# A change to a kernel

A Trainium2 kernel in Tile. Each change is traced through the code before it is run; then its result is given, and at the end why.

## The inputs

From the reference program:

~~~python
D_MODEL = 1024
BATCH = 1
SEQ = 256
DEPTH = 2
PLE_DIM = 256
HEAD_DIM = 64
DIFF_HEADS = 4
DIFF_QK = 2 * HEAD_DIM
DIFF_V = 2 * HEAD_DIM
FOX_HEADS = 4
FOX_DIM = HEAD_DIM
RET_HEADS = 4
RET_DIM = HEAD_DIM
WA = DIFF_HEADS * DIFF_V
WB = FOX_HEADS * FOX_DIM
WC = RET_HEADS * RET_DIM
MIX_WIDTH = WA + WB + WC
IN_SIZES = (DIFF_HEADS * DIFF_QK, DIFF_HEADS * DIFF_QK, WA, WB, WB, WB, FOX_HEADS, WC, WC, WC, WC)
IN_COLS = sum(IN_SIZES)
Q_BLOCK = 128
RET_CHUNK = 128
RET_THETA = 10000.0
D_FF_DENSE = 2816
N_EXPERTS = 8
TOP_K = 2
D_FF_EXPERT = 3584
N_DENSE = (DEPTH + 1) // 2
N_MOE = DEPTH // 2
EPS = 1e-6
NEG_INF = -1e30
kernel_name = "hymba_diff_fox_retnet_moe_trunk"
_drawn_inputs = setup_inputs
def setup_inputs(seed: int = 0) -> dict:
    key = jax.random.key(seed)
    ks = jax.random.split(key, 26)
    f32 = jnp.float32
    def nrm(k, shape, scale):
        return jax.random.normal(k, shape, f32) * scale
    def gain(k, shape):
        return 1.0 + 0.05 * jax.random.normal(k, shape, f32)
    return {
        "x": nrm(ks[0], (BATCH, SEQ, D_MODEL), 1.0),
        "p": nrm(ks[1], (DEPTH, BATCH, SEQ, PLE_DIM), 1.0),
        "norm_mix": gain(ks[2], (DEPTH, D_MODEL)),
        "w_in": nrm(ks[3], (DEPTH, D_MODEL, IN_COLS), D_MODEL ** -0.5),
        "b_forget": 3.0 + 0.5 * jax.random.normal(ks[4], (DEPTH, FOX_HEADS), f32),
        "lambda_q1": nrm(ks[5], (DEPTH, HEAD_DIM), 0.1),
        "lambda_k1": nrm(ks[6], (DEPTH, HEAD_DIM), 0.1),
        "lambda_q2": nrm(ks[7], (DEPTH, HEAD_DIM), 0.1),
        "lambda_k2": nrm(ks[8], (DEPTH, HEAD_DIM), 0.1),
        "diff_subln": gain(ks[9], (DEPTH, DIFF_V)),
        "ret_gn": gain(ks[10], (DEPTH, WC)),
        "w_out": nrm(ks[11], (DEPTH, MIX_WIDTH, D_MODEL), MIX_WIDTH ** -0.5),
        "norm_ffn": gain(ks[12], (DEPTH, D_MODEL)),
        "dense_w_gate": nrm(ks[13], (N_DENSE, D_MODEL, D_FF_DENSE), D_MODEL ** -0.5),
        "dense_w_up": nrm(ks[14], (N_DENSE, D_MODEL, D_FF_DENSE), D_MODEL ** -0.5),
        "dense_w_down": nrm(ks[15], (N_DENSE, D_FF_DENSE, D_MODEL), D_FF_DENSE ** -0.5),
        "router": nrm(ks[16], (N_MOE, D_MODEL, N_EXPERTS), D_MODEL ** -0.5),
        "moe_w_gate": nrm(ks[17], (N_MOE, N_EXPERTS, D_MODEL, D_FF_EXPERT), D_MODEL ** -0.5),
        "moe_w_up": nrm(ks[18], (N_MOE, N_EXPERTS, D_MODEL, D_FF_EXPERT), D_MODEL ** -0.5),
        "moe_w_down": nrm(ks[19], (N_MOE, N_EXPERTS, D_FF_EXPERT, D_MODEL), D_FF_EXPERT ** -0.5),
        "ple_norm": gain(ks[20], (DEPTH, D_MODEL)),
        "ple_gate": nrm(ks[21], (DEPTH, D_MODEL, D_MODEL), D_MODEL ** -0.5),
        "ple_proj": nrm(ks[22], (DEPTH, PLE_DIM, D_MODEL), PLE_DIM ** -0.5),
        "final_norm": gain(ks[23], (D_MODEL,)),
    }
def setup_inputs(seed=0):
    import zlib
    import numpy as np
    out = dict(_drawn_inputs(seed))
    spreads = {}
    factors = {'ple_norm': 4.411}
    for name, (base, spread) in spreads.items():
        noise = np.random.default_rng([zlib.crc32(name.encode()), seed]).standard_normal(out[name].shape)
        drawn = base * np.exp(spread * noise) if base else spread * noise
        out[name] = __import__('jax').numpy.asarray(drawn.astype(out[name].dtype))
    for name, factor in factors.items():
        out[name] = (out[name] * factor).astype(out[name].dtype)
    return out
~~~

## The kernel

This version passes the check below. Parts that the changes do not touch are left out, as marked.

~~~python
import math
from contextlib import ExitStack
import numpy as np
import concourse.bass as bass
import concourse.tile as tile
from concourse import mybir
from concourse.bass import ds
from concourse._compat import with_exitstack
FT = mybir.dt.float32
FR = mybir.dt.float32r
I32 = mybir.dt.int32
AF = mybir.ActivationFunctionType
OP = mybir.AluOpType
PSUM = bass.MemoryType.PSUM
D = 1024
S = 256
NT = 2
KD = D // 128
DEPTH = 2
PLE = 256
FD = 2816
FE = 3584
NE = 8
CAP = 128
EPS = 1e-6
NEG = -1e30
QA, KA, VA, QB, KB, VB, FB, QC, KC, VC, GC, END = 0, 512, 1024, 1536, 1792, 2048, 2304, 2308, 2564, 2820, 3076, 3332
_WIDTHS = [("ident", 128), ("mask", 384), ("tri", 128), ("cos", 256), ("sin", 256), ("decay", 4 * 256),
           ("slots", 128), ("below", 64), ("crow", 3), ("experts", 8)]
_AT = {}
# ... lines 31 to 34 left out
NCONST = _n
WMAX = 8 * 260
def _constants():
    c = np.zeros((128, NCONST), np.float32)
    def put(name, a):
        lo, hi = _AT[name]
        c[:, lo:hi] = np.asarray(a, np.float64).reshape(128, hi - lo)
# ... lines 42 to 53 left out
        for w, sc in ((0, 1.0), (1, 0.125)):
# ... lines 55 to 76 left out
def hymba_trunk(ctx: ExitStack, tc: tile.TileContext, A: dict, out: bass.AP, stop=None, cap=CAP, dump=None):
    nc = tc.nc
    V, G, ACT, PE = nc.vector, nc.gpsimd, nc.scalar, nc.tensor
    pool = lambda name, bufs=1, **k: ctx.enter_context(tc.tile_pool(name=name, bufs=bufs, **k))
    scoped = lambda name, bufs=1, side="left": tc.tile_pool(name=name, bufs=bufs, side=side, reuse_waits="tile")
    cp = pool("consts")
    small = pool("small", 4)
    psum = pool("psum", 4, space=PSUM)
    gp = pool("gains", 1)
    def mmtile():
        return psum.tile([128, 512], FT, name="mm", tag="mm")
    def aux():
        return psum.tile([128, 512], FT, name="aux", tag="aux")
    h = cp.tile([128, NT, D], FT, name="h")
    ident = cp.tile([128, 128], FT, name="ident")
    mhalf = cp.tile([128, 8], FT, name="mhalf")
    G.memset(mhalf, -0.5)
    ones = cp.tile([128, 128], FT, name="ones")
    G.memset(ones, 1.0)
    C = {}
    def load(t, src):
        nc.sync.dma_start(t, src)
        return t
    def const(name, p):
        lo, hi = _AT[name]
        C[name] = load(p.tile([128, hi - lo], FT, name="c_" + name), A["consts"][:, lo:hi])
        return C[name]
    def bcast(row, n, p, name, **k):
        return load(p.tile([128, n], FT, name=name, **k),
                    bass.AP(tensor=row.tensor, offset=row.offset, ap=[[0, 128], [1, n]]))
    load(h[:, 0], A["x"][0, :128, :])
    gain_0 = bcast(A["norm_mix"][0], D, gp, "gain")
    load(ident, A["consts"][:, _AT["ident"][0]:_AT["ident"][1]])
    load(h[:, 1], A["x"][0, 128:, :])
    work = pool("work", 1)
    class Ring:
        def __init__(self, p, raw, parts):
            self.p, self.raw, self.parts = p, raw, parts
            self.more, self.n = None, 0
        def widen(self, p, raw):
            self.more, self.extra, self.n = p, raw, 0
        def unit(self, src, nk, n):
            p, bufs = self.p, self.raw
            if self.more is not None:
                at, all_ = self.n % (self.raw + self.extra), self.raw + self.extra
                if (at + 1) * self.extra // all_ > at * self.extra // all_:
                    p, bufs = self.more, self.extra
                self.n += 1
            r = p.tile([128, WMAX], FT, name="raw", tag="raw", bufs=bufs)
            v = r[:, :nk * n].rearrange("p (k n) -> p k n", k=nk)
            load(v, src.rearrange("(k p) n -> p k n", p=128))
            hi = self.p.tile([128, WMAX], FR, name="whi", tag="whi", bufs=self.parts)
            lo = self.p.tile([128, WMAX], FR, name="wlo", tag="wlo", bufs=self.parts)
            hv = hi[:, :nk * n].rearrange("p (k n) -> p k n", k=nk)
            lv = lo[:, :nk * n].rearrange("p (k n) -> p k n", k=nk)
            for k in (slice(0, nk // 2), slice(nk // 2, nk)):
                ACT.copy(hv[:, k], v[:, k])
                V.tensor_tensor(lv[:, k], v[:, k], hv[:, k].bitcast(FT), op=OP.subtract)
            return hv, lv
    def mm(o, a, b, start, stop):
        PE.matmul(o, a, b, start=start, stop=stop, skip_group_check=True)
    def tok_mm(o, x, ks, unit, n0, n, t, start, stop):
        xh, xl = x
        wh, wl = unit
        r = slice(t * 128, (t + 1) * 128)
        for j, k in enumerate(ks):
            mm(o, xh[:, k, r], wh[:, j, n0:n0 + n], start and j == 0, False)
            mm(o, xl[:, k, r], wh[:, j, n0:n0 + n], False, False)
        for j, k in enumerate(ks):
            mm(o, xh[:, k, r], wl[:, j, n0:n0 + n], False, stop and j == len(ks) - 1)
    def col_mm(o, x, ks, unit, c0, start, stop):
        xh, xl = x
        wh, wl = unit
        c = slice(c0, c0 + 128)
        for j, k in enumerate(ks):
            mm(o, wh[:, j, c], xh[:, k, :], start and j == 0, False)
            mm(o, wh[:, j, c], xl[:, k, :], False, False)
        for j, k in enumerate(ks):
            mm(o, wl[:, j, c], xh[:, k, :], False, stop and j == len(ks) - 1)
    def split(hi, lo, src):
        ACT.copy(hi, src)
        V.tensor_tensor(lo, src, hi.bitcast(FT), op=OP.subtract)
    def rsqrt_mean(ss, n, scale=1.0):
        v = small.tile([128, 8], FT, name="rs_v")
        r = small.tile([128, 8], FT, name="rs_r")
        G.tensor_scalar(v[:, :n], ss, scale, EPS, op0=OP.mult, op1=OP.add)
        G.tensor_tensor(r[:, :n], v[:, :n], mhalf[:, :n], op=OP.pow)
        return r
    HALF = (slice(0, 512), slice(512, 1024))
    sums = {}
    def squares(t, n):
        if t not in sums:
            sums[t] = small.tile([128, 2], FT, name="rms_ss")
        sq = work.tile([128, 512], FT, name="sq")
        ACT.activation(sq, h[:, t, HALF[n]], AF.Square, accum_out=sums[t][:, n:n + 1])
    def add_h(t, n, a):
        V.tensor_tensor(h[:, t, HALF[n]], h[:, t, HALF[n]], a, op=OP.add)
        squares(t, n)
    def rms_rows(t, g, o, done=None):
        ss = sums.pop(t)
        tot = small.tile([128, 1], FT, name="rms_tot")
        G.tensor_tensor(tot, ss[:, 0:1], ss[:, 1:2], op=OP.add)
        r = rsqrt_mean(tot, 1, 1.0 / D)
        for n in range(2):
            V.scalar_tensor_tensor(o[:, HALF[n]], h[:, t, HALF[n]], r[:, :1], g[:, HALF[n]], op0=OP.mult, op1=OP.mult)
            if done:
                done(n)
    def turn(src, x, t, k0=0, n=4):
        ps = aux()
        for j in range(n):
            PE.transpose(ps[:, j * 128:(j + 1) * 128], src[:, j * 128:(j + 1) * 128], ident)
        v = ps[:, :n * 128].rearrange("p (k n) -> p k n", k=n)
        r = slice(t * 128, (t + 1) * 128)
        split(x[0][:, k0:k0 + n, r], x[1][:, k0:k0 + n, r], v)
    def gain(row):
        return bcast(row, D, gp, "gain")
    def new_x(p):
        xh = p.tile([128, KD, S], FR, name="xh", tag="xh")
        xl = p.tile([128, KD, S], FR, name="xl", tag="xl")
        return xh, xl
    def norm_turned(p, xnp, g):
        x = new_x(p)
        for t in range(NT):
            xn = xnp.tile([128, D], FT, name="xn", tag="xn")
            rms_rows(t, g, xn, lambda n: turn(xn[:, HALF[n]], x, t, 4 * n))
        return x
    for t in range(NT):
        for n in range(2):
            squares(t, n)
    def mixer(i, ring, xp, xnp, mp, wk):
        win = A["w_in"][i]
        g = gain_0 if i == 0 else gain(A["norm_mix"][i])
        x = norm_turned(xp, xnp, g)
        lam_init = 0.8 - 0.6 * math.exp(-0.3 * i)
        K = {}
        def tok_chunks(*chunks):
            work = []
            for c0, n, evict in chunks:
                if n > 260:
                    us = [(ring.unit(win[kk * 512:(kk + 1) * 512, c0:c0 + n], 4, n), range(4 * kk, 4 * kk + 4))
                          for kk in range(2)]
                else:
                    us = [(ring.unit(win[:, c0:c0 + n], 8, n), range(8))]
                work.append((n, evict, us))
                constants(c0)
            for t in range(NT):
                for n, evict, us in work:
                    ps = mmtile()
                    for j, (u, ks) in enumerate(us):
                        tok_mm(ps[:, :n], x, ks, u, 0, n, t, j == 0, j == len(us) - 1)
                    evict(t, ps)
        def constants(c0):
            if c0 == VB:
                if i == 0:
                    const("tri", cp)
                K["crow"] = const("crow", mp)
                K["cos"], K["sin"] = const("cos", mp), const("sin", mp)
            elif c0 == QC:
                K["mask"] = const("mask", mp)
                K["decay"] = const("decay", mp)
            elif c0 == VC:
                K["rgn"] = bcast(A["ret_gn"][i], 256, mp, "rgn")
                diff_lambda()
        def col_half(c0, o, half):
            u = ring.unit(win[:, c0 + half * 256:c0 + half * 256 + 256], 8, 256)
            for j in range(2):
                ps = mmtile()
                col_mm(ps[:, :S], x, range(8), u, j * 128, True, True)
                ACT.copy(o[:, 2 * half + j], ps[:, :S])
        otok = [xnp.tile([128, D], FT, name="xn", tag="xn") for t in range(NT)]
        def softmax_head(q, k, s, extra=None):
# ... lines 248 to 252 left out
            nz = wk.tile([128, 384], FT, name="nz")
            nm = small.tile([128, 2], FT, name="nm")
# ... lines 255 to 257 left out
            e = wk.tile([128, 384], FT, name="e", bufs=6)
# ... lines 259 to 262 left out
        def turn_w(w):
            ps = aux()
            for j in range(3):
                PE.transpose(ps[:, j * 128:(j + 1) * 128], w[:, j * 128:(j + 1) * 128], ident)
            wt = wk.tile([128, 384], FT, name="wt")
            ACT.copy(wt, ps[:, :384])
            return wt
        def av(o, wt, v, c0, n):
            c = slice(c0, c0 + n)
            mm(o[:, 0], wt[:, :128], v[:, 0, c], True, True)
            mm(o[:, 1], wt[:, 128:256], v[:, 0, c], True, False)
            mm(o[:, 1], wt[:, 256:], v[:, 1, c], False, True)
        va = mp.tile([128, NT, 512], FT, name="va")
        qa = mp.tile([128, 4, S], FT, name="qa")
        ka = mp.tile([128, 4, S], FT, name="ka")
        def diff_lambda():
            lq = mp.tile([128, 4, 64], FT, name="lq")
# ... lines 280 to 284 left out
            ls = small.tile([128, 2], FT, name="ls")
            le = small.tile([128, 2], FT, name="le")
            nlam = mp.tile([128, 1], FT, name="nlam")
            lj = wk.tile([128, 64], FT, name="lj", bufs=1)
# ... lines 289 to 294 left out
        def diff_scores(p):
            s = small.tile([128, 4], FT, name="ds")
# ... lines 297 to 308 left out
        def diff_out(p):
# ... lines 310 to 313 left out
            ss = small.tile([128, 2], FT, name="dss")
            for t in range(NT):
                sq = wk.tile([128, 128], FT, name="sq", bufs=1)
# ... lines 317 to 321 left out
        vb = mp.tile([128, NT, 256], FT, name="vb")
        fb = mp.tile([128, NT, 4], FT, name="fb")
        qkb = mp.tile([128, 4, S], FT, name="qkb")
        def vb_evict(t, ps):
            ACT.copy(vb[:, t], ps[:, :256])
            V.tensor_tensor(fb[:, t], ps[:, 256:260], bf, op=OP.add)
        def fox_rows():
            fz = small.tile([128, NT, 4], FT, name="fz", bufs=1)
            fe = small.tile([128, NT, 4], FT, name="fe", bufs=1)
# ... lines 331 to 336 left out
            sp = wk.tile([128, 2, NT, 4, 32], FT, name="rot_a", bufs=1)
# ... lines 338 to 342 left out
            for z in range(2):
# ... lines 344 to 349 left out
                rh = wk.tile([128, S], FR, name="row_h", bufs=1)
                row = mp.tile([128, S], FR, name=f"row{z}")
                ACT.copy(rh, ps[:, :S])
                rt = wk.tile([128, S], FT, name="row_t", bufs=1)
# ... lines 354 to 356 left out
        def fox_scores(hd):
            r = slice(64 * (hd % 2), 64 * (hd % 2) + 64)
            rr = slice(32 * hd, 32 * hd + 4)
            s = small.tile([128, 2], FT, name="fs", bufs=4)
            e = softmax_head(qkb[r, hd // 2], qkb[r, 2 + hd // 2], s, (K["row", 0][rr], K["row", 1][rr]))
            V.reciprocal(s, s)
            K["e", hd] = e, s
        def fox_out(hd):
            e, s = K.pop(("e", hd))
            wt = turn_w(e)
            ps = aux()
            o = ps[:, :128].rearrange("p (t n) -> p t n", t=NT)
            av(o, wt, vb, hd * 64, 64)
            for t in range(NT):
                V.tensor_scalar(otok[t][:, 512 + hd * 64:576 + hd * 64], o[:, t], s[:, t:t + 1], None, op0=OP.mult)
        qkc = mp.tile([128, 4, S], FT, name="qkc")
        vc = mp.tile([128, NT, 256], FT, name="vc")
        gc = mp.tile([128, NT, 256], FT, name="gc")
        oc = mp.tile([128, NT * 4, 64], FT, name="oc")
        def rotate(t, ps):
# ... lines 377 to 379 left out
            a = wk.tile([128, 2, 4, 64], FT, name="rot_a", bufs=1)
            b = wk.tile([128, 2, 4, 64], FT, name="rot_b", bufs=1)
# ... lines 382 to 393 left out
        def ret_scores(hd):
            dec = K["decay"].rearrange("p (h n) -> p h n", h=4)
            r = slice(64 * (hd % 2), 64 * (hd % 2) + 64)
            q, k = qkc[r, hd // 2], qkc[r, 2 + hd // 2]
            ps = aux()
            mm(ps[:, :256], k[:, :128], q, True, True)
            mm(ps[:, 256:384], k[:, 128:], q[:, 128:], True, True)
            at = wk.tile([128, 384], FT, name="at", bufs=4)
            V.tensor_tensor(at[:, :256], ps[:, :256], dec[:, hd], op=OP.mult)
            V.tensor_tensor(at[:, 256:], ps[:, 256:384], dec[:, hd, :128], op=OP.mult)
            K["at", hd] = at
        def ret_out():
# ... lines 406 to 410 left out
            mu = small.tile([128, 8], FT, name="mu", bufs=1)
# ... lines 412 to 414 left out
            sq = wk.tile([128, 2, 4, 64], FT, name="rot_b", bufs=1).rearrange("p w h d -> p (w h) d")
            ACT.activation(sq, oc, AF.Square)
            va8 = small.tile([128, 8], FT, name="va8", bufs=1)
# ... lines 418 to 423 left out
        def gc_evict(t, ps):
            ACT.activation(gc[:, t], ps[:, :256], AF.Silu)
# ... lines 426 to 458 left out
        for t in range(NT):
            V.tensor_tensor(otok[t][:, 768:], oc[:, 4 * t:4 * t + 4].rearrange("p g n -> p (g n)"), gc[:, t],
                            op=OP.mult)
        wout = A["w_out"][i]
        y = [[mmtile() for n in range(2)] for t in range(NT)]
        ox = new_x(xp)
        ks_ = (4, 6, 0, 2)
        for k in ks_:
            u = ring.unit(wout[k * 128:(k + 2) * 128, :], 2, D)
            for t in range(NT):
                turn(otok[t][:, k * 128:(k + 2) * 128], ox, t, k, 2)
                for n in range(2):
                    tok_mm(y[t][n], ox, range(k, k + 2), u, n * 512, 512, t, k == ks_[0], k == ks_[-1])
                    if k == ks_[-1]:
                        add_h(t, n, y[t][n])
    def ple_rows(i, ring, pp, wk):
        pt = wk.tile([128, NT, PLE], FT, name="ptok", bufs=1)
        for t in range(NT):
            load(pt[:, t], A["p"][i, 0, t * 128:(t + 1) * 128, :])
        px = (wk.tile([128, 2, S], FR, name="pxh", bufs=1), wk.tile([128, 2, S], FR, name="pxl", bufs=1))
        for t in range(NT):
            turn(pt[:, t], px, t, 0, 2)
        u = ring.unit(A["ple_proj"][i], 2, D)
        for t in range(NT):
            for n in range(2):
                ps = mmtile()
                tok_mm(ps, px, range(2), u, n * 512, 512, t, True, True)
                ACT.copy(pp[:, t, n * 512:(n + 1) * 512], ps)
    def ple(i, ring, xp, xnp, pp, wk):
        g = gain(A["ple_norm"][i])
        x = norm_turned(xp, xnp, g)
        w = A["ple_gate"][i]
        for n in range(2):
            us = [ring.unit(w[kk * 512:(kk + 1) * 512, n * 512:(n + 1) * 512], 4, 512) for kk in range(2)]
            for t in range(NT):
                ps = mmtile()
                for kk in range(2):
                    tok_mm(ps, x, range(4 * kk, 4 * kk + 4), us[kk], 0, 512, t, kk == 0, kk == 1)
                c = slice(n * 512, (n + 1) * 512)
                sg = wk.tile([128, 512], FT, name="ple_sg")
                ACT.activation(sg, ps, AF.Sigmoid)
                V.tensor_tensor(sg, sg, pp[:, t, c], op=OP.mult)
                add_h(t, n, sg)
    def dense(ring, xp, xnp, fp, between):
        g = gain(A["norm_ffn"][0])
        x = norm_turned(xp, xnp, g)
        wg, wu, wd = A["dense_w_gate"][0], A["dense_w_up"][0], A["dense_w_down"][0]
        y = [[aux() for n in range(2)] for t in range(NT)]
        NF = FD // 256
        prev = None
        def down(f, hx):
            u = ring.unit(wd[f * 256:(f + 1) * 256, :], 2, D)
            for t in range(NT):
                for n in range(2):
                    tok_mm(y[t][n], hx, range(2), u, n * 512, 512, t, f == 0, f == NF - 1)
                    if f == NF - 1:
                        add_h(t, n, y[t][n])
        for f in range(NF):
# ... lines 517 to 519 left out
            hx = (fp.tile([128, 2, S], FR, name="hh"), fp.tile([128, 2, S], FR, name="hl"))
            if f == 0:
                for t in range(NT):
                    for z in range(2):
                        tok_mm(ps[t][:, z * 256:(z + 1) * 256], x, range(8), us[z], 0, 256, t, True, True)
            else:
                for z in range(2):
                    for j in range(2):
                        col_mm(ps[j][:, z * 256:(z + 1) * 256], x, range(8), us[z], j * 128, True, True)
            for j in range(2):
                sg = fp.tile([128, S], FT, name="sg")
                ACT.activation(sg, ps[j][:, :256], AF.Silu)
                V.tensor_tensor(sg, sg, ps[j][:, 256:], op=OP.mult)
                if f == 0:
                    turn(sg, hx, j, 0, 2)
                else:
                    split(hx[0][:, j], hx[1][:, j], sg)
            if f > 0:
                down(f - 1, prev)
            prev = hx
        down(NF - 1, prev)
        between()
    def moe(ring, ep, between):
        g = gain(A["norm_ffn"][1])
        xrow = ep.tile([128, NT, D], FT, name="xrow", bufs=1)
        rt = ep.tile([128, KD, NE], FT, name="router", bufs=1)
        load(rt, A["router"][0].rearrange("(k p) e -> p k e", p=128))
        slots = const("slots", ep)
        below = const("below", ep).rearrange("p (e j) -> p e j", e=NE)
        lg = ep.tile([128, NT, NE], FT, name="lg", bufs=1)
        rank = ep.tile([128, NT, NE], FT, name="rank", bufs=1)
        sel = ep.tile([128, NT, NE], FT, name="sel", bufs=1)
        gate = ep.tile([128, NT, NE], FT, name="gate", bufs=1)
        slot = ep.tile([128, NT, NE], FT, name="slot", bufs=1)
        s1 = ep.tile([128, 4], FT, name="s1", bufs=1)
        for t in range(NT):
            xn = xrow[:, t]
            xt = ep.tile([128, KD, 128], FT, name="xt_e", tag=("yxh", "yxl")[t], bufs=1)
            def turned(n):
                ps = aux()
                for j in range(4):
                    PE.transpose(ps[:, j * 128:(j + 1) * 128], xn[:, (4 * n + j) * 128:(4 * n + j + 1) * 128], ident)
                ACT.copy(xt[:, 4 * n:4 * n + 4], ps.rearrange("p (k n) -> p k n", k=4))
            rms_rows(t, g, xn, turned)
            ps = aux()
            for k in range(KD):
                mm(ps[:, :NE], xt[:, k], rt[:, k], k == 0, k == KD - 1)
            l = lg[:, t]
            V.tensor_copy(l, ps[:, :NE])
            cmp = ep.tile([128, 2, NE, NE], FT, name="cmp", bufs=2)
            lj = l[:, None, :].to_broadcast([128, NE, NE])
            li = l[:, :, None].to_broadcast([128, NE, NE])
            V.tensor_tensor(cmp[:, 0], lj, li, op=OP.is_gt)
            V.tensor_tensor(cmp[:, 1], lj, li, op=OP.is_equal)
            V.tensor_tensor(cmp[:, 1], cmp[:, 1], below, op=OP.mult)
            V.tensor_tensor(cmp[:, 0], cmp[:, 0], cmp[:, 1], op=OP.add)
            V.tensor_reduce(rank[:, t], cmp[:, 0], axis=mybir.AxisListType.X, op=OP.add)
            V.tensor_scalar(sel[:, t], rank[:, t], 2.0, None, op0=OP.is_lt)
            V.tensor_reduce(s1[:, t:t + 1], l, axis=mybir.AxisListType.X, op=OP.max, negate=True)
            ex = ep.tile([128, NE], FT, name="ex", bufs=2)
            ACT.activation(ex, l, AF.Exp, bias=s1[:, t:t + 1])
            V.scalar_tensor_tensor(ex, ex, 1.0, sel[:, t], op0=OP.mult, op1=OP.mult, accum_out=s1[:, 2 + t:3 + t])
            V.reciprocal(s1[:, 2 + t:3 + t], s1[:, 2 + t:3 + t])
            V.tensor_scalar(gate[:, t], ex, s1[:, 2 + t:3 + t], None, op0=OP.mult)
        between()
        ps = aux()
        tri = C["tri"]
        mm(ps[:, :NE], tri, sel[:, 0], True, True)
        mm(ps[:, NE:2 * NE], ones[:, :128], sel[:, 0], True, False)
        mm(ps[:, NE:2 * NE], tri, sel[:, 1], False, True)
        mm(ps[:, 2 * NE:3 * NE], ones[:, :128], sel[:, 0], True, False)
        mm(ps[:, 2 * NE:3 * NE], ones[:, :128], sel[:, 1], False, True)
        for t in range(NT):
            V.tensor_tensor(slot[:, t], sel[:, t], ps[:, t * NE:(t + 1) * NE], op=OP.mult)
        V.tensor_scalar(slot, slot, -1.0, None, op0=OP.add)
        cmax = ep.tile([128, 1], FT, name="cmax", bufs=1)
        cmax_i = ep.tile([1, 1], I32, name="cmax_i", bufs=1)
        V.tensor_reduce(cmax, ps[:, 2 * NE:3 * NE], axis=mybir.AxisListType.X, op=OP.max)
        V.tensor_copy(cmax_i, cmax[0:1])
        wg, wu, wd = A["moe_w_gate"][0], A["moe_w_up"][0], A["moe_w_down"][0]
        NF = FE // 512
        def rows(w, e, r0, n, c):
            if isinstance(e, int):
                return w[e, r0:r0 + n, c]
            return w[ds(e, 1), r0:r0 + n, c].rearrange("o r c -> (o r) c")
        def prepare(col, n):
            pe = ep.tile([128, NT, 128], FT, name="pe")
            for t in range(NT):
                if n < 128:
                    V.memset(pe[:, t, n:], 0.0)
                V.tensor_scalar(pe[:, t, :n], slots[:, :n], col(t), None, op0=OP.is_equal)
            xg = (ep.tile([128, KD, 128], FR, name="xgh"), ep.tile([128, KD, 128], FR, name="xgl"))
            for k0 in (0, 4):
                ps = aux()
                for j in range(4):
                    k = k0 + j
                    for t in range(NT):
                        mm(ps[:, j * 128:(j + 1) * 128], xrow[:, t, k * 128:(k + 1) * 128], pe[:, t],
                           t == 0, t == NT - 1)
                split(xg[0][:, k0:k0 + 4], xg[1][:, k0:k0 + 4], ps.rearrange("p (k n) -> p k n", k=4))
            ps = aux()
            for t in range(NT):
                PE.transpose(ps[:, t * 128:(t + 1) * 128], pe[:, t], ident)
            pt = ep.tile([128, NT, 128], FR, name="pt")
            ACT.copy(pt, ps[:, :256].rearrange("p (t n) -> p t n", t=NT))
            return xg, pt
        def gate_up(e, f, xg):
            c = slice(f * 512, (f + 1) * 512)
            ps = []
            for w in (wg, wu):
                p1 = mmtile()
                for kk in range(2):
                    u = ring.unit(rows(w, e, kk * 512, 512, c), 4, 512)
                    tok_mm(p1, xg, range(4 * kk, 4 * kk + 4), u, 0, 512, 0, kk == 0, kk == 1)
                ps.append(p1)
            sg = ep.tile([128, 512], FT, name="sg")
            ACT.activation(sg, ps[0], AF.Silu)
            V.tensor_tensor(sg, sg, ps[1], op=OP.mult)
            return sg
        def down(e, f, sg, y):
            hx = (ep.tile([128, 4, 128], FR, name="hxh"), ep.tile([128, 4, 128], FR, name="hxl"))
            turn(sg, hx, 0, 0)
            for kk in range(2):
                u = ring.unit(rows(wd, e, f * 512 + kk * 256, 256, slice(0, D)), 2, D)
                for n in range(2):
                    tok_mm(y[n], (hx[0][:, 2 * kk:2 * kk + 2], hx[1][:, 2 * kk:2 * kk + 2]), range(2), u, n * 512,
                           512, 0, f == 0 and kk == 0, f == NF - 1 and kk == 1)
        def scatter(y, pt, gcol):
            yx = (ep.tile([128, D], FR, name="yxh", tag="yxh", bufs=1), ep.tile([128, D], FR, name="yxl", tag="yxl", bufs=1))
            for n in range(2):
                c = slice(n * 512, (n + 1) * 512)
                split(yx[0][:, c], yx[1][:, c], y[n])
            for t in range(NT):
                for n in range(2):
                    c = slice(n * 512, (n + 1) * 512)
                    ps = aux()
                    for z in range(2):
                        mm(ps, pt[:, t], yx[z][:, c], z == 0, z == 1)
                    V.scalar_tensor_tensor(h[:, t, c], ps, gcol(t), h[:, t, c], op0=OP.mult, op1=OP.add)
        class Job:
            def __init__(self, e, col, n, gcol):
                self.e, self.col, self.n, self.gcol = e, col, n, gcol
                self.y = None
            def prepare(self):
                self.xg, self.pt = prepare(self.col, self.n)
            def down(self, f, sg):
                if f == 0:
                    self.y = [aux() for n in range(2)]
                down(self.e, f, sg, self.y)
                if f == NF - 1:
                    scatter(self.y, self.pt, self.gcol)
        def run(jobs):
            jobs[0].prepare()
            pend = None
            for n, job in enumerate(jobs):
                for f in range(NF):
                    sg = gate_up(job.e, f, job.xg)
                    if pend is not None:
                        pend[0].down(*pend[1:])
                    pend = (job, f, sg)
                    if f == NF - 3 and n + 1 < len(jobs):
                        jobs[n + 1].prepare()
            pend[0].down(*pend[1:])
        run([Job(e, lambda t, e=e: slot[:, t, e:e + 1], cap, lambda t, e=e: gate[:, t, e:e + 1]) for e in range(NE)])
        experts = const("experts", ep)
        ei = ep.tile([128, 1], FT, name="ei", bufs=1)
        hot = ep.tile([128, NE], FT, name="hot", bufs=1)
        se = ep.tile([128, NT, 2], FT, name="se", bufs=1)
        V.memset(ei, 0.0)
        n_max = nc.values_load(cmax_i[0:1, 0:1], min_val=0, max_val=S)
        with tc.If(n_max > cap):
            with tc.For_i(0, NE, 1) as e:
                V.tensor_scalar(hot, experts, ei, None, op0=OP.is_equal)
                V.tensor_scalar(ei, ei, 1.0, None, op0=OP.add)
                for t in range(NT):
                    for z, src in ((0, slot), (1, gate)):
                        hj = ep.tile([128, NE], FT, name="hj", bufs=2)
                        V.scalar_tensor_tensor(hj, hot, 1.0, src[:, t], op0=OP.mult, op1=OP.mult,
                                               accum_out=se[:, t, z:z + 1])
                for s0 in range(cap, S, 128):
                    sc = ep.tile([128, NT], FT, name="sc", bufs=2)
                    V.tensor_scalar(sc, se[:, :, 0], float(-s0), None, op0=OP.add)
                    run([Job(e, lambda t: sc[:, t:t + 1], min(128, S - s0), lambda t: se[:, t, 1:2])])
    def store():
        for t in range(NT):
            nc.sync.dma_start(out[0, t * 128:(t + 1) * 128, :], h[:, t])
    ring = Ring(pool("ring"), 4, 3)
    with scoped("xt", 2, "right") as xp, scoped("xn", 2, "right") as xnp:
        for i in range(DEPTH):
            with scoped(f"mix{i}") as mp, scoped(f"mixw{i}", 2) as wk:
                mixer(i, ring, xp, xnp, mp, wk)
            if stop == f"mix{i}":
                return store()
            if i == 0:
                with scoped("ffn", 2) as fp, scoped("ple0") as pl:
                    pp = pl.tile([128, NT, D], FT, name="pp")
                    dense(ring, xp, xnp, fp, lambda: ple_rows(0, ring, pp, fp))
                    if stop == "ffn0":
                        return store()
                    ple(0, ring, xp, xnp, pp, fp)
                    if stop == "ple0":
                        return store()
    with scoped("ringB") as rp, scoped("ple1") as pl:
        ring.widen(rp, 5)
        pp = pl.tile([128, NT, D], FT, name="pp")
        with scoped("moe", 2, "right") as ep:
            moe(ring, ep, lambda: ple_rows(1, ring, pp, ep))
        if stop == "moe":
            return store()
        with scoped("xt1", 1, "right") as xp, scoped("xn1", 2, "right") as xnp:
            for t in range(NT):
                for n in range(2):
                    squares(t, n)
            ple(1, ring, xp, xnp, pp, xnp)
            g = gain(A["final_norm"])
            for t in range(NT):
                o = xnp.tile([128, D], FT, name="xn", tag="xn")
                rms_rows(t, g, o, lambda n: nc.sync.dma_start(out[0, t * 128:(t + 1) * 128, HALF[n]], o[:, HALF[n]]))
_INS = ['x', 'p', 'norm_mix', 'w_in', 'b_forget', 'lambda_q1', 'lambda_k1', 'lambda_q2', 'lambda_k2', 'diff_subln',
        'ret_gn', 'w_out', 'norm_ffn', 'dense_w_gate', 'dense_w_up', 'dense_w_down', 'router', 'moe_w_gate',
        'moe_w_up', 'moe_w_down', 'ple_norm', 'ple_gate', 'ple_proj', 'final_norm']
_OUTS = [((1, S, D), 'float32')]
def kernel(**inputs):
    import concourse.bacc as _bacc
    from concourse.bass_utils import run_bass_kernel_spmd as _run
    nc = _bacc.Bacc("TRN2", target_bir_lowering=False, num_devices=1)
    arrays, aps = {}, {}
    for name in _INS + ["consts"]:
        a = _constants() if name == "consts" else np.ascontiguousarray(inputs[name])
        arrays[f"in_{name}_dram"] = a
        aps[name] = nc.dram_tensor(f"in_{name}_dram", a.shape, mybir.dt.from_np(a.dtype), kind="ExternalInput").ap()
    shape, dtype = _OUTS[0]
    o = nc.dram_tensor("out_0_dram", shape, mybir.dt.from_np(np.dtype(dtype)), kind="ExternalOutput").ap()
# ... lines 753 to 757 left out
~~~

## The check

Each version is built for the chip and then run in the instruction-level simulator with its race detector on. The run must end, and the outputs must be finite and agree with the reference within bounds. A version can fail by a data race, a semaphore race, a deadlock, NaN or inf, wrong values, a read of memory that it has not written, or a refusal by the build. The simulator fills memory that was never written with NaN and refuses most reads of bytes that still belong to an earlier tile. Tile gives a tile its slot at its first write; tiles of one tag take their slots in the order in which the code first writes them, while other ready work may be reordered; a deadlock over slots is found when the kernel is built.

## Change 1, to the kernel above

~~~diff
--- before.py
+++ after.py
@@ -104,10 +104,17 @@
     def bcast(row, n, p, name, **k):
         return load(p.tile([128, n], FT, name=name, **k),
                     bass.AP(tensor=row.tensor, offset=row.offset, ap=[[0, 128], [1, n]]))
-    load(h[:, 0], A["x"][0, :128, :])
-    gain_0 = bcast(A["norm_mix"][0], D, gp, "gain")
+    HALF = (slice(0, 512), slice(512, 1024))
+    def load_x(t):
+        for n in range(2):
+            load(h[:, t, HALF[n]], A["x"][0, t * 128:(t + 1) * 128, HALF[n]])
+    g_row = gp.tile([128, D], FT, name="gain")
+    load(g_row[0:1], A["norm_mix"][0:1])
+    load_x(0)
     load(ident, A["consts"][:, _AT["ident"][0]:_AT["ident"][1]])
-    load(h[:, 1], A["x"][0, 128:, :])
+    gain_0 = [aux() for n in range(2)]
+    for n in range(2):
+        PE.matmul(gain_0[n], ones[0:1], g_row[0:1, HALF[n]], start=True, stop=True)
     work = pool("work", 1)
     class Ring:
         def __init__(self, p, raw, parts):
@@ -115,7 +122,7 @@
             self.more, self.n = None, 0
         def widen(self, p, raw):
             self.more, self.extra, self.n = p, raw, 0
-        def unit(self, src, nk, n):
+        def fetch(self, src, nk, n, pieces=1):
             p, bufs = self.p, self.raw
             if self.more is not None:
                 at, all_ = self.n % (self.raw + self.extra), self.raw + self.extra
@@ -124,7 +131,13 @@
                 self.n += 1
             r = p.tile([128, WMAX], FT, name="raw", tag="raw", bufs=bufs)
             v = r[:, :nk * n].rearrange("p (k n) -> p k n", k=nk)
-            load(v, src.rearrange("(k p) n -> p k n", p=128))
+            w = src.rearrange("(k p) n -> p k n", p=128)
+            for j in range(pieces):
+                k = slice(j * nk // pieces, (j + 1) * nk // pieces)
+                load(v[:, k], w[:, k])
+            return v, nk, n
+        def unit(self, src, nk, n):
+            v, nk, n = self.fetch(src, nk, n) if not isinstance(src, tuple) else src
             hi = self.p.tile([128, WMAX], FR, name="whi", tag="whi", bufs=self.parts)
             lo = self.p.tile([128, WMAX], FR, name="wlo", tag="wlo", bufs=self.parts)
             hv = hi[:, :nk * n].rearrange("p (k n) -> p k n", k=nk)
@@ -162,7 +175,6 @@
         G.tensor_scalar(v[:, :n], ss, scale, EPS, op0=OP.mult, op1=OP.add)
         G.tensor_tensor(r[:, :n], v[:, :n], mhalf[:, :n], op=OP.pow)
         return r
-    HALF = (slice(0, 512), slice(512, 1024))
     sums = {}
     def squares(t, n):
         if t not in sums:
@@ -178,9 +190,11 @@
         G.tensor_tensor(tot, ss[:, 0:1], ss[:, 1:2], op=OP.add)
         r = rsqrt_mean(tot, 1, 1.0 / D)
         for n in range(2):
-            V.scalar_tensor_tensor(o[:, HALF[n]], h[:, t, HALF[n]], r[:, :1], g[:, HALF[n]], op0=OP.mult, op1=OP.mult)
+            gn = g[n] if isinstance(g, list) else g[:, HALF[n]]
+            V.scalar_tensor_tensor(o[:, HALF[n]], h[:, t, HALF[n]], r[:, :1], gn, op0=OP.mult, op1=OP.mult)
             if done:
                 done(n)
+        return r
     def turn(src, x, t, k0=0, n=4):
         ps = aux()
         for j in range(n):
@@ -200,10 +214,7 @@
             xn = xnp.tile([128, D], FT, name="xn", tag="xn")
             rms_rows(t, g, xn, lambda n: turn(xn[:, HALF[n]], x, t, 4 * n))
         return x
-    for t in range(NT):
-        for n in range(2):
-            squares(t, n)
-    def mixer(i, ring, xp, xnp, mp, wk):
+    def mixer(i, ring, xp, xnp, mp, wk, first=None, after=None):
         win = A["w_in"][i]
         g = gain_0 if i == 0 else gain(A["norm_mix"][i])
         x = norm_turned(xp, xnp, g)
@@ -216,7 +227,8 @@
                     us = [(ring.unit(win[kk * 512:(kk + 1) * 512, c0:c0 + n], 4, n), range(4 * kk, 4 * kk + 4))
                           for kk in range(2)]
                 else:
-                    us = [(ring.unit(win[:, c0:c0 + n], 8, n), range(8))]
+                    src = first if first is not None and c0 == VB else win[:, c0:c0 + n]
+                    us = [(ring.unit(src, 8, n), range(8))]
                 work.append((n, evict, us))
                 constants(c0)
             for t in range(NT):
@@ -471,6 +483,8 @@
                     tok_mm(y[t][n], ox, range(k, k + 2), u, n * 512, 512, t, k == ks_[0], k == ks_[-1])
                     if k == ks_[-1]:
                         add_h(t, n, y[t][n])
+                        if after:
+                            after(t, n)
     def ple_rows(i, ring, pp, wk):
         pt = wk.tile([128, NT, PLE], FT, name="ptok", bufs=1)
         for t in range(NT):
@@ -540,10 +554,8 @@
         down(NF - 1, prev)
         between()
     def moe(ring, ep, between):
-        g = gain(A["norm_ffn"][1])
+        g = gain_1
         xrow = ep.tile([128, NT, D], FT, name="xrow", bufs=1)
-        rt = ep.tile([128, KD, NE], FT, name="router", bufs=1)
-        load(rt, A["router"][0].rearrange("(k p) e -> p k e", p=128))
         slots = const("slots", ep)
         below = const("below", ep).rearrange("p (e j) -> p e j", e=NE)
         lg = ep.tile([128, NT, NE], FT, name="lg", bufs=1)
@@ -553,19 +565,12 @@
         slot = ep.tile([128, NT, NE], FT, name="slot", bufs=1)
         s1 = ep.tile([128, 4], FT, name="s1", bufs=1)
         for t in range(NT):
-            xn = xrow[:, t]
-            xt = ep.tile([128, KD, 128], FT, name="xt_e", tag=("yxh", "yxl")[t], bufs=1)
-            def turned(n):
-                ps = aux()
-                for j in range(4):
-                    PE.transpose(ps[:, j * 128:(j + 1) * 128], xn[:, (4 * n + j) * 128:(4 * n + j + 1) * 128], ident)
-                ACT.copy(xt[:, 4 * n:4 * n + 4], ps.rearrange("p (k n) -> p k n", k=4))
-            rms_rows(t, g, xn, turned)
             ps = aux()
             for k in range(KD):
-                mm(ps[:, :NE], xt[:, k], rt[:, k], k == 0, k == KD - 1)
+                mm(ps[:, :NE], hT[:, k, t * 128:(t + 1) * 128], rg[:, k], k == 0, k == KD - 1)
+            r = rms_rows(t, g, xrow[:, t])
             l = lg[:, t]
-            V.tensor_copy(l, ps[:, :NE])
+            V.tensor_scalar(l, ps[:, :NE], r[:, :1], None, op0=OP.mult)
             cmp = ep.tile([128, 2, NE, NE], FT, name="cmp", bufs=2)
             lj = l[:, None, :].to_broadcast([128, NE, NE])
             li = l[:, :, None].to_broadcast([128, NE, NE])
@@ -581,7 +586,6 @@
             V.scalar_tensor_tensor(ex, ex, 1.0, sel[:, t], op0=OP.mult, op1=OP.mult, accum_out=s1[:, 2 + t:3 + t])
             V.reciprocal(s1[:, 2 + t:3 + t], s1[:, 2 + t:3 + t])
             V.tensor_scalar(gate[:, t], ex, s1[:, 2 + t:3 + t], None, op0=OP.mult)
-        between()
         ps = aux()
         tri = C["tri"]
         mm(ps[:, :NE], tri, sel[:, 0], True, True)
@@ -639,12 +643,13 @@
         def down(e, f, sg, y):
             hx = (ep.tile([128, 4, 128], FR, name="hxh"), ep.tile([128, 4, 128], FR, name="hxl"))
             turn(sg, hx, 0, 0)
-            for kk in range(2):
-                u = ring.unit(rows(wd, e, f * 512 + kk * 256, 256, slice(0, D)), 2, D)
-                for n in range(2):
-                    tok_mm(y[n], (hx[0][:, 2 * kk:2 * kk + 2], hx[1][:, 2 * kk:2 * kk + 2]), range(2), u, n * 512,
-                           512, 0, f == 0 and kk == 0, f == NF - 1 and kk == 1)
-        def scatter(y, pt, gcol):
+            us = [None, None]
+            for kk, n in ((0, 0), (0, 1), (1, 0), (1, 1)) if f < NF - 1 else ((0, 0), (1, 0), (0, 1), (1, 1)):
+                if us[kk] is None:
+                    us[kk] = ring.unit(rows(wd, e, f * 512 + kk * 256, 256, slice(0, D)), 2, D)
+                tok_mm(y[n], (hx[0][:, 2 * kk:2 * kk + 2], hx[1][:, 2 * kk:2 * kk + 2]), range(2), us[kk], n * 512,
+                       512, 0, f == 0 and kk == 0, f == NF - 1 and kk == 1)
+        def scatter(y, pt, gcol, last):
             yx = (ep.tile([128, D], FR, name="yxh", tag="yxh", bufs=1), ep.tile([128, D], FR, name="yxl", tag="yxl", bufs=1))
             for n in range(2):
                 c = slice(n * 512, (n + 1) * 512)
@@ -656,9 +661,12 @@
                     for z in range(2):
                         mm(ps, pt[:, t], yx[z][:, c], z == 0, z == 1)
                     V.scalar_tensor_tensor(h[:, t, c], ps, gcol(t), h[:, t, c], op0=OP.mult, op1=OP.add)
+                    if last:
+                        squares(t, n)
+        between()
         class Job:
-            def __init__(self, e, col, n, gcol):
-                self.e, self.col, self.n, self.gcol = e, col, n, gcol
+            def __init__(self, e, col, n, gcol, last=False):
+                self.e, self.col, self.n, self.gcol, self.last = e, col, n, gcol, last
                 self.y = None
             def prepare(self):
                 self.xg, self.pt = prepare(self.col, self.n)
@@ -667,8 +675,12 @@
                     self.y = [aux() for n in range(2)]
                 down(self.e, f, sg, self.y)
                 if f == NF - 1:
-                    scatter(self.y, self.pt, self.gcol)
-        def run(jobs):
+                    scatter(self.y, self.pt, self.gcol, self.last)
+        def run_alone(job):
+            job.prepare()
+            for f in range(NF):
+                job.down(f, gate_up(job.e, f, job.xg))
+        def run(jobs, at, overflow):
             jobs[0].prepare()
             pend = None
             for n, job in enumerate(jobs):
@@ -677,37 +689,68 @@
                     if pend is not None:
                         pend[0].down(*pend[1:])
                     pend = (job, f, sg)
+                    if f == 0 and n == at:
+                        overflow()
                     if f == NF - 3 and n + 1 < len(jobs):
                         jobs[n + 1].prepare()
             pend[0].down(*pend[1:])
-        run([Job(e, lambda t, e=e: slot[:, t, e:e + 1], cap, lambda t, e=e: gate[:, t, e:e + 1]) for e in range(NE)])
         experts = const("experts", ep)
         ei = ep.tile([128, 1], FT, name="ei", bufs=1)
         hot = ep.tile([128, NE], FT, name="hot", bufs=1)
         se = ep.tile([128, NT, 2], FT, name="se", bufs=1)
-        V.memset(ei, 0.0)
-        n_max = nc.values_load(cmax_i[0:1, 0:1], min_val=0, max_val=S)
-        with tc.If(n_max > cap):
-            with tc.For_i(0, NE, 1) as e:
-                V.tensor_scalar(hot, experts, ei, None, op0=OP.is_equal)
-                V.tensor_scalar(ei, ei, 1.0, None, op0=OP.add)
-                for t in range(NT):
-                    for z, src in ((0, slot), (1, gate)):
-                        hj = ep.tile([128, NE], FT, name="hj", bufs=2)
-                        V.scalar_tensor_tensor(hj, hot, 1.0, src[:, t], op0=OP.mult, op1=OP.mult,
-                                               accum_out=se[:, t, z:z + 1])
-                for s0 in range(cap, S, 128):
-                    sc = ep.tile([128, NT], FT, name="sc", bufs=2)
-                    V.tensor_scalar(sc, se[:, :, 0], float(-s0), None, op0=OP.add)
-                    run([Job(e, lambda t: sc[:, t:t + 1], min(128, S - s0), lambda t: se[:, t, 1:2])])
+        def overflow():
+            V.memset(ei, 0.0)
+            n_max = nc.values_load(cmax_i[0:1, 0:1], min_val=0, max_val=S)
+            with tc.If(n_max > cap):
+                with tc.For_i(0, NE, 1) as e:
+                    V.tensor_scalar(hot, experts, ei, None, op0=OP.is_equal)
+                    V.tensor_scalar(ei, ei, 1.0, None, op0=OP.add)
+                    for t in range(NT):
+                        for z, src in ((0, slot), (1, gate)):
+                            hj = ep.tile([128, NE], FT, name="hj", bufs=2)
+                            V.scalar_tensor_tensor(hj, hot, 1.0, src[:, t], op0=OP.mult, op1=OP.mult,
+                                                   accum_out=se[:, t, z:z + 1])
+                    for s0 in range(cap, S, 128):
+                        sc = ep.tile([128, NT], FT, name="sc", bufs=2)
+                        V.tensor_scalar(sc, se[:, :, 0], float(-s0), None, op0=OP.add)
+                        run_alone(Job(e, lambda t: sc[:, t:t + 1], min(128, S - s0), lambda t: se[:, t, 1:2]))
+        run([Job(e, lambda t, e=e: slot[:, t, e:e + 1], cap, lambda t, e=e: gate[:, t, e:e + 1], e == NE - 1)
+             for e in range(NE)], NE // 2, overflow)
     def store():
         for t in range(NT):
             nc.sync.dma_start(out[0, t * 128:(t + 1) * 128, :], h[:, t])
     ring = Ring(pool("ring"), 4, 3)
+    first = ring.fetch(A["w_in"][0][:, VB:VB + 260], 8, 260, 2)
+    load_x(1)
+    for t in range(NT):
+        for n in range(2):
+            squares(t, n)
+    hT = rg = gain_1 = None
+    def scaled_router():
+        g = gain(A["norm_ffn"][1])
+        rt = load(cp.tile([128, KD, NE], FT, name="router"), A["router"][0].rearrange("(k p) e -> p k e", p=128))
+        ps = aux()
+        for k in range(KD):
+            PE.matmul(ps[:, k:k + 1], g[0:1, k * 128:(k + 1) * 128], ones[0:1, 0:1], start=True, stop=True,
+                      skip_group_check=True)
+        V.tensor_tensor(rt, rt, ps[:, :KD, None].to_broadcast([128, KD, NE]), op=OP.mult)
+        return g, rt
+    def turn_h(t, n):
+        ps = aux()
+        for j in range(4):
+            k = 4 * n + j
+            PE.transpose(ps[:, j * 128:(j + 1) * 128], h[:, t, k * 128:(k + 1) * 128], ident)
+        ACT.copy(hT[:, 4 * n:4 * n + 4, t * 128:(t + 1) * 128], ps.rearrange("p (k n) -> p k n", k=4))
     with scoped("xt", 2, "right") as xp, scoped("xn", 2, "right") as xnp:
         for i in range(DEPTH):
             with scoped(f"mix{i}") as mp, scoped(f"mixw{i}", 2) as wk:
-                mixer(i, ring, xp, xnp, mp, wk)
+                def after(t, n):
+                    nonlocal hT, rg, gain_1
+                    if hT is None:
+                        hT = xp.tile([128, KD, S], FT, name="hT", tag="xh")
+                        gain_1, rg = scaled_router()
+                    turn_h(t, n)
+                mixer(i, ring, xp, xnp, mp, wk, first if i == 0 else None, after if i == DEPTH - 1 else None)
             if stop == f"mix{i}":
                 return store()
             if i == 0:
@@ -727,9 +770,6 @@
         if stop == "moe":
             return store()
         with scoped("xt1", 1, "right") as xp, scoped("xn1", 2, "right") as xnp:
-            for t in range(NT):
-                for n in range(2):
-                    squares(t, n)
             ple(1, ring, xp, xnp, pp, xnp)
             g = gain(A["final_norm"])
             for t in range(NT):
~~~

### Trace

1. Hunks in order.
 - Start: `HALF` moves up, `x` loads in halves, one row `g_row` (gp, tag "gain"), `gain_0` becomes two `aux` PSUM tiles filled by a K=1 matmul.
 - Ring: `fetch` split from `unit`, with `pieces` (tag "raw").
 - `rms_rows` takes a list for `g` and returns `r`.
 - First `squares` loop moves below the ring.
 - `mixer` gains `first` and `after`.
 - `moe`: `gain_1`, `hT`, `rg` replace gain, router load and transposes; `between()` moves down.
 - `down` reorders n and kk at the last f; `scatter` does `squares` when `last`; `run_alone`; `overflow()` runs inside `run`.
 - Trunk: `scaled_router`, `turn_h`, `after`; the second `squares` loop goes.

2. Gain matmul. `PE.matmul(gain_0[n], ones[0:1], g_row[0:1, HALF[n]], ...)`: stationary [1,128], moving [1,512], both fp32 in SBUF; output [128,512], 2 KiB per partition, one bank. `ones` comes from `G.memset`, and row 0 of `g_row` from its load. No line reads rows 1 to 127 of `g_row`. Result: gain[n] on every partition.

3. Does the vector engine read two PSUM tensors? `scalar_tensor_tensor(o, h, r[:, :1], gn)`: `h` is SBUF, `r` an SBUF pointer scalar, `gn` PSUM. The Trainium skill allows VectorE one PSUM tensor input, so this is legal.

4. Do the held `aux` slots starve `turn`? Four slots: gain_0 holds two. t=0 turns take the other two; each is released by `split`. For t=1, n=0, the STT is gain_0[0]'s last reader and precedes that turn, and an earlier turn slot is free in any case. For n=1 likewise. No cycle. `g_row`'s slot is next wanted by the dense gain, after the matmuls.

5. `fetch`. `w_in` columns VB..VB+260 with nk=8, n=260: 2080 elements, equal to WMAX. Pieces: k 0:4 and 4:8, covering all eight. `unit` sees a tuple and unpacks `v, nk, n`; an AP takes the other branch. The chunk list itself is left out, but `c0 == VB` guards the substitution, and width 260 spans VB to QC (2048 to 2308). The raw slot is held longer; three others remain.

6. Sums. First trips: `squares` for t 0 and 1 are traced after both `load_x`, before `norm_turned` pops. Before moe, `add_h` in mixer 1 writes `sums`; moe pops them. In the last expert's `scatter`, `squares(t, n)` follows the final add to `h[:, t, c]`; `ple` pops them. The removed loop is covered because overflow runs at job 4, before job 7's scatter. Tag "rms_ss" has four slots and two live tiles.

7. Router algebra. `scaled_router`: column k of `ps` is g[k*128:(k+1)*128] as [128,1], by lhsT `g[0:1, ...]` and `ones[0:1, 0:1]`. Eight matmuls with start share a bank: each clears bits, not data, per the skill's zero-region account, and each overwrites its own column, so all eight survive. `V.tensor_tensor(rt, rt, broadcast)` has one PSUM input and writes in place with the same pattern. Then l = r·Σ h·g·router, equal to the old logits up to rounding; `r` is the `rs_r` tile returned by `rms_rows`, with four slots. The `gain` slot's earlier owner, mixer 1's norm gain, was last read in its `norm_turned`; `gain_1` is next displaced in `ple(1)`, after moe's reads.

8. `turn_h`. It runs after `add_h(t, n, ...)`, for k = 4n..4n+3: trips (0,0), (0,1), (1,0), (1,1) fill all of `hT[:, 0:8, 0:256]`. Mixer 1 holds x and ox in the two "xh" slots; hT is the third and takes x's, whose readers all precede the output projection. PSUM: y uses the four "mm" banks, while turn, router and turn_h cycle through "aux".

9. Is `hT` still intact in moe? `xp` closes after the DEPTH loop, and `scoped("moe", 2, "right")` then takes the same side. `hT` is read afterwards by `mm(ps[:, :NE], hT[:, k, ...], rg[:, k], ...)`. The pools use `reuse_waits="tile"`, and a tile's release depends on all of its accessors, these matmuls included. So an ep tile over those bytes must wait for the matmul of t=1.

10. Can that wait close a cycle? Suppose `slots`, `below`, `lg` or `xrow` lies on hT. The t=1 matmuls need only hT, rg and a free aux bank. Two aux tiles hold t=0 and t=1 logits, and earlier ones are drained by ACT or V. Nothing there waits on ep. `xrow`'s t=0 write would merely wait for PE. No cycle is found. Whether a closed pool's tile may still be named is for the builder, and the printed lines do not show a refusal; this stays the open risk.

11. `between()`. `ple_rows(1, ...)` still makes the first ring unit in moe, so `ring.n` is unchanged. Its ep tiles are single and private; `pp` is read only by `ple`.

12. `down` order. f=0..5: (0,0),(0,1),(1,0),(1,1). f=6: (0,0),(1,0),(0,1),(1,1). y[0] starts at f=0, kk=0 and ends at f=6, kk=1 in either order; y[1] the same. At f=6 both units are alive together: two of three `whi`/`wlo` slots, so it fits.

13. Overflow in mid-run, at n=4, f=0. Pending job 3, f=6 has been taken down and scattered first, so y of job 3 is gone and y of job 4 is not yet made. Live: job 4's xg, pt and one sg. Overflow's `prepare` takes the second xgh/xgl/pe/pt slot (job 3's, released). `run_alone` keeps one sg at a time: slot two of two. aux: y two, turn one. Job 5 prepares at f=4, later. `V.memset(ei, 0.0)` and `cmax_i` precede their reads. Additions to h commute.

14. Left-out lines (`_constants`, the diff and fox bodies, the chunk list) decide none of this.

15. Weighing. Arithmetic, banks, slots and order close. The riskiest new access is moe's read of `hT` after its pool has closed; `reuse_waits="tile"`, with a release that depends on every accessor, closes it as far as can be seen. If that fails, the first symptom could be a data race or a read of bytes owned by another tile. The forecast is a pass, with that doubt kept.

Verdict before the run: it passes the check (chance of passing: 60 in 100).

### Result

The version deadlocked.

~~~text
DeadlockException: Deadlock detected!
Tile gain_14351 (needed by I-14352, InstDMACopy from kernel.py::98) is waiting for a slot of tag 'gain' (without tag= or offset=, a tile's tag is its name) of pool 'gains' (bufs=1); all of that tag's slots are held by gain_14143.
Tile sg_9387 (needed by I-9248, BassTileConditionalBlock from kernel.py::704) is waiting for a slot of tag 'sg' (without tag= or offset=, a tile's tag is its name) of pool 'moe' (bufs=2); only 1 of that tag's slots is held (by sg_9159), but this control-flow block can't start until as many are free as its body uses.
If the tiles on a line above must be live at the same time, raise bufs= for their tag or give some of them another tag.
  line 793, in kernel: with tile.TileContext(nc) as tc:
~~~

## Trying a fix

The line on `sg` names the root. After `sg = gate_up(...)` of job 4, f=0, `pend` keeps that tile (sg_9159) until the next trip's `down`, but `overflow()` is called first. Its `tc.If` body runs `run_alone`, which traces seven `sg` tiles and so uses both slots; one is free. The held tile's `turn` is traced after the block and first writes an `aux` tile, as the body does too, and tiles of one tag are first written in code order, so neither moves. Step 13 counted one at a time. The line `if f == 0 and n == at:` set it off. The `gain` line follows from it: the last two gains are those of `ple(1)` and `final_norm`, and gain_14143 waits for `h`. One repair is to leave no `sg` pending at the block. Taking job 4 down first would hold two `aux` banks. Draining job 3 before job 4's `gate_up` costs no memory.

~~~diff
--- before.py
+++ after.py
@@ -686,10 +686,12 @@
             for n, job in enumerate(jobs):
                 for f in range(NF):
+                    if f == 0 and n == at:
+                        pend[0].down(*pend[1:])
+                        pend = None
+                        overflow()
                     sg = gate_up(job.e, f, job.xg)
                     if pend is not None:
                         pend[0].down(*pend[1:])
                     pend = (job, f, sg)
-                    if f == 0 and n == at:
-                        overflow()
                     if f == NF - 3 and n + 1 < len(jobs):
                         jobs[n + 1].prepare()
~~~

At the block, job 3 has been taken down and scattered, so both `sg` slots and all `aux` and `mm` banks can come free. Job 4 still holds one `xgh`, `xgl` and `pt` each; the body prepares once, since `range(128, 256, 128)` has one trip, and takes the other slot. No space is added. The doubt is another held tag that this message hid, or a later fault around `hT`, whose pool has closed. A pass is likelier. Chance of passing: 72 in 100.

The patched version passed the check.

The pass confirms that the deadlock goes when the block is traced before job 4's first `gate_up`, with job 3 drained, so that no `sg` is pending; job 3 was already drained before the block in the version that failed. The patched version was not run on a chip. It gives up one overlap: job 3's last `down` and its scatter are now traced before job 4's first `gate_up`, not after it. The rest of the change stays, `overflow()` at job 4 included. The run does not test whether a third `sg` slot would have sufficed. No other printed place needs mending.

## Why change 1 failed

The rule comes from the message: a control-flow block "can't start until as many are free as its body uses". A tile written before the block, not used in it, and used after it by work that cannot be moved ahead of the block therefore takes a slot of its tag away from the body for the whole wait. In the kernel before the change the block came after `run` had drained with its last `pend[0].down(*pend[1:])`, so no `sg` was outstanding.

On a chip. The build stops while the instructions are being ordered, so no program exists and nothing reaches a chip.

The trace in hindsight. Step 13 visited the place and listed the live tiles rightly, "Live: job 4's xg, pt and one sg", but went wrong in "`run_alone` keeps one sg at a time: slot two of two". It took the block's demand to be the tiles alive at one moment, while the message counts the slots that the body uses, and asks for them before the block starts.

The printed code showed the clash: `sg = ep.tile([128, 512], FT, name="sg")` inside `gate_up`, called for seven values of f against 2 slots, while `pend` still held a tile last read after `overflow()`.

Step 15 put the main risk on `hT` read after its pool closed. The patched version keeps those lines and passed, so that doubt was not the fault. Step 15's "Arithmetic, banks, slots and order close" was false for the slots, since it rested on step 13's count.

To carry over. When a Tile `If` or loop block is moved into the middle of a software pipeline, list each tile written before it, not used in it and still used after it, and compare the free slots of its tag with all the slots that the body's tiles of that tag use, not with the number alive at once.
